# A change to a kernel

A Trainium2 kernel in Tile. Each change is traced through the code before it is run; then its result is given, and at the end why.

## The inputs

From the reference program:

~~~python
D_MODEL = 1024
BATCH = 1
SEQ = 512
DEPTH = 1
CTX_LEN = 256
GRID_W = 64
N_HEADS = 8
HEAD_DIM = 64
V_DIM = 2 * HEAD_DIM
QK_WIDTH = N_HEADS * 2 * HEAD_DIM
ATTN_WIDTH = N_HEADS * V_DIM
POOL_WINDOWS = (2, 4, 8, 16)
POOL_GROUPS = len(POOL_WINDOWS)
POOL_GROUP_DIM = 128
POOL_WIDTH = POOL_GROUPS * POOL_GROUP_DIM
N_BRANCH = 2
D_FF = 2816
ROPE_BASE = 10000.0
ROPE_AXIS_DIM = HEAD_DIM // 2
Q_BLOCK = 128
N_MOD = 9
EPS = 1e-6
Q_OFF = 0
K_OFF = Q_OFF + QK_WIDTH
V_OFF = K_OFF + QK_WIDTH
P_OFF = V_OFF + ATTN_WIDTH
G_OFF = P_OFF + POOL_WIDTH
IN_COLS = G_OFF + N_BRANCH * D_MODEL
kernel_name = "hybrid_diffattn_pool_macaron_dit"
_drawn_inputs = setup_inputs
def setup_inputs(seed: int = 0) -> dict:
    key = jax.random.key(seed)
    ks = jax.random.split(key, 21)
    def nrm(k, shape, s):
        return jax.random.normal(k, shape, jnp.float32) * s
    return {
        "x": nrm(ks[0], (BATCH, SEQ, D_MODEL), 1.0),
        "c": nrm(ks[1], (BATCH, D_MODEL), 1.0),
        "ctx": nrm(ks[2], (BATCH, CTX_LEN, D_MODEL), 1.0),
        "c_ctx": nrm(ks[3], (D_MODEL,), 1.0),
        "w_mod": nrm(ks[4], (DEPTH, D_MODEL, N_MOD * D_MODEL), 0.5 * D_MODEL ** -0.5),
        "b_mod": nrm(ks[5], (DEPTH, N_MOD * D_MODEL), 0.01),
        "g_norm": 1.0 + nrm(ks[6], (DEPTH, 3, D_MODEL), 0.02),
        "w_ffn_gu": nrm(ks[7], (DEPTH, 2, D_MODEL, 2 * D_FF), D_MODEL ** -0.5),
        "w_ffn_down": nrm(ks[8], (DEPTH, 2, D_FF, D_MODEL), D_FF ** -0.5),
        "w_in": nrm(ks[9], (DEPTH, D_MODEL, IN_COLS), D_MODEL ** -0.5),
        "lambda_q1": nrm(ks[10], (DEPTH, HEAD_DIM), 0.1),
        "lambda_k1": nrm(ks[11], (DEPTH, HEAD_DIM), 0.1),
        "lambda_q2": nrm(ks[12], (DEPTH, HEAD_DIM), 0.1),
        "lambda_k2": nrm(ks[13], (DEPTH, HEAD_DIM), 0.1),
        "g_subln": 1.0 + nrm(ks[14], (DEPTH, V_DIM), 0.02),
        "w_pool": nrm(ks[15], (DEPTH, POOL_GROUPS, POOL_GROUP_DIM, POOL_GROUP_DIM), POOL_GROUP_DIM ** -0.5),
        "pool_scale": 1.0 + nrm(ks[16], (DEPTH, POOL_WIDTH), 0.02),
        "w_branch_attn": nrm(ks[17], (DEPTH, ATTN_WIDTH, D_MODEL), ATTN_WIDTH ** -0.5),
        "w_branch_pool": nrm(ks[18], (DEPTH, POOL_WIDTH, D_MODEL), POOL_WIDTH ** -0.5),
        "w_out": nrm(ks[19], (DEPTH, D_MODEL, D_MODEL), D_MODEL ** -0.5),
        "g_final": 1.0 + nrm(ks[20], (D_MODEL,), 0.02),
    }
def setup_inputs(seed=0):
    import zlib
    import numpy as np
    out = dict(_drawn_inputs(seed))
    spreads = {}
    factors = {'b_mod': 5.408,
     'g_norm': 8.0,
     'lambda_q1': 200.0,
     'lambda_k1': 2.924,
     'lambda_q2': 50.704,
     'lambda_k2': 26.168,
     'g_subln': 200.0,
     'pool_scale': 69.341,
     'g_final': 27.467}
    for name, (base, spread) in spreads.items():
        noise = np.random.default_rng([zlib.crc32(name.encode()), seed]).standard_normal(out[name].shape)
        drawn = base * np.exp(spread * noise) if base else spread * noise
        out[name] = jnp.asarray(drawn.astype(out[name].dtype))
    for name, factor in factors.items():
        out[name] = (out[name] * factor).astype(out[name].dtype)
    return out
~~~

## The kernel

This version passes the check below.

~~~python
from collections import deque
from contextlib import ExitStack
import numpy as np
import concourse.bass as bass
import concourse.tile as tile
from concourse import mybir
from concourse._compat import with_exitstack
F32 = mybir.dt.float32
F32R = mybir.dt.float32r
AF = mybir.ActivationFunctionType
ALU = mybir.AluOpType
AX = mybir.AxisListType
PSUM = bass.MemoryType.PSUM
P = 128
D = 1024
KT = D // P
SEQ = 512
CTX = 256
KEYS = SEQ + CTX
FF = 2816
NJ = FF // P
HEADS = 8
WINDOWS = (2, 4, 8, 16)
GRID_W = 64
EPS = 1e-6
OUT_SCALE = 0.8
CHUNKS = (4, 4, 4, 4, 2, 4)
PARTS = 4
FILL_0, FILL_A, FILL_B = 3.9, 2.6, 2.6
Q_COL, K_COL, V_COL, U_COL, G_COL = 0, 1024, 2048, 3072, 3584
V_W = U_COL - V_COL
def shape_constants():
    t = np.arange(SEQ)
    row, col = t // GRID_W, t % GRID_W
    half = 16
    freqs = np.float32(10000.0) ** (-np.arange(half, dtype=np.float32) / np.float32(half))
    cs = np.zeros((2, P, SEQ), np.float32)
    for d in range(P):
        pos = row if (d % 64) < 32 else col
        ang = pos.astype(np.float32) * freqs[d % 16]
        cs[0, d] = np.cos(ang)
        cs[1, d] = np.sin(ang) * np.float32(-1.0 if d % 32 < 16 else 1.0)
    edge = np.zeros((len(WINDOWS), 16), np.float32)
    for g, w in enumerate(WINDOWS):
        lo = np.clip(t - w // 2, 0, SEQ)
        hi = np.clip(t + w - w // 2, 0, SEQ)
        r = np.float32(w) / (hi - lo).astype(np.float32)
        edge[g] = np.concatenate([r[:8], r[-8:]])
    edge = np.ascontiguousarray(np.broadcast_to(edge, (P,) + edge.shape))
    return {"rope": np.ascontiguousarray(cs.transpose(1, 0, 2)), "edge": edge,
            "ident": np.eye(P, dtype=np.float32)}
class Filler:
    def __init__(self):
        self.queue = deque()
        self.debt = 0.0
    def add(self, gen):
        self.queue.append(gen)
    def run(self, us):
        us += self.debt
        while us > 0 and self.queue:
            try:
                us -= next(self.queue[0])
            except StopIteration:
                self.queue.popleft()
        self.debt = us if self.queue else 0.0
    def finish(self, gen):
        while gen in self.queue:
            for _ in self.queue[0]:
                pass
            self.queue.popleft()
        self.debt = 0.0
@with_exitstack
def tile_layer(ctx: ExitStack, tc: tile.TileContext, a: dict, out: bass.AP):
    nc = tc.nc
    pool = lambda name, stack=ctx, **kw: stack.enter_context(
        tc.tile_pool(name=name, reuse_waits="tile", **kw))
    cst = pool("cst", bufs=1)
    wts = pool("wts", bufs=4)
    tmp = pool("tmp", bufs=8)
    hp = pool("hp", bufs=1)
    xo = pool("xo", bufs=1)
    dr = ctx.enter_context(tc.tile_pool(name="dr", bufs=1, space=bass.MemoryType.DRAM))
    LAT, CX = 0, 1
    def f32(ap):
        return ap.bitcast(F32)
    def scratch(n=512):
        t = tmp.tile([P, 512], F32, name="tmp")
        return t[:, 0:n]
    def split(hi, lo, src, lo_engine=None):
        nc.scalar.activation(out=hi, in_=src, func=AF.Copy)
        (lo_engine or nc.vector).tensor_tensor(out=lo, in0=src, in1=f32(hi), op=ALU.subtract)
    def weights(src, lo_engine=None):
        _, k, n = src.shape
        raw = wts.tile([P, 1024], F32, name="w_raw", bufs=3)
        hi = wts.tile([P, 1024], F32R, name="w_hi")
        lo = wts.tile([P, 1024], F32R, name="w_lo")
        v = lambda t: t[:, 0:k * n].rearrange("p (k n) -> p k n", n=n)
        nc.sync.dma_start(out=v(raw), in_=src)
        split(hi[:, 0:k * n], lo[:, 0:k * n], raw[:, 0:k * n], lo_engine)
        return v(hi), v(lo)
    def mm3(outs, wh, wl, acts, start, stop):
        for o, (ah, al) in zip(outs, acts):
            nc.tensor.matmul(out=o, lhsT=wh, rhs=ah, start=start, stop=False)
            nc.tensor.matmul(out=o, lhsT=wh, rhs=al, start=False, stop=False)
        for o, (ah, al) in zip(outs, acts):
            nc.tensor.matmul(out=o, lhsT=wl, rhs=ah, start=False, stop=stop)
        return sum(o.shape[-1] for o in outs) * 3 / 2400.0
    ident = cst.tile([P, P], F32, name="ident")
    c_col, bm_col, gn_col, gf_col, pscale_col, sub_col, NV = 0, 16, 88, 112, 120, 124, 125
    vecs = cst.tile([P, NV], F32, name="vecs")
    nc.sync.dma_start(out=vecs, in_=a["vecs"])
    vec = lambda c: vecs[:, c:c + 1]
    ones = cst.tile([P, P], F32, name="ones")
    nc.vector.memset(ones, 1.0)
    mean_w = cst.tile([P, P], F32, name="mean_w")
    nc.vector.memset(mean_w, 1.0 / D)
    eps = cst.tile([P, 1], F32, name="eps")
    nc.vector.memset(eps, EPS)
    eps_o = cst.tile([P, 1], F32, name="eps_o")
    nc.vector.memset(eps_o, EPS * 2.0 ** -16)
    cond = cst.tile([P, KT, 32], F32, name="cond")
    nc.vector.memset(cond, 0.0)
    dummy = cst.tile([P, 1], F32, name="dummy")
    psum_stack = ExitStack()
    psum = {"ring": pool("ps_a", psum_stack, bufs=7, space=PSUM)}
    ps_m = pool("ps_m", psum_stack, bufs=1, space=PSUM)
    def bank(n=512):
        t = psum["ring"].tile([P, 512], F32, name="ps")
        return t[:, 0:n]
    def table(func, after):
        nc.scalar.activation(out=dummy, in_=after[:, 0:1], func=func, scale=0.0, bias=eps)
    table(AF.Silu, eps)
    for s in range(2):
        nc.scalar.activation(out=cond[:, :, s], in_=vecs[:, c_col + 8 * s:c_col + 8 * s + 8], func=AF.Silu)
    gsub = cst.tile([P, 1], F32, name="gsub")
    nc.vector.tensor_scalar(out=gsub, in0=vec(sub_col), scalar1=OUT_SCALE * 2.0 ** -8, scalar2=None, op0=ALU.mult)
    edge = cst.tile([P, 4, 16], F32, name="edge")
    nlam = cst.tile([P, 1], F32, name="nlam")
    def lambdas():
        lrow = scratch(256).rearrange("p (a b) -> p a b", b=64)
        nc.sync.dma_start(out=lrow, in_=a["lams"].broadcast_to([P, 4, 64]))
        lp = scratch(128).rearrange("p (a b) -> p a b", b=64)
        nc.vector.tensor_tensor(out=lp, in0=lrow[:, 0::2, :], in1=lrow[:, 1::2, :], op=ALU.mult)
        ls = cst.tile([P, 2], F32, name="ls")
        nc.vector.tensor_reduce(out=ls, in_=lp, axis=AX.X, op=ALU.add)
        nc.scalar.activation(out=ls, in_=ls, func=AF.Exp)
        nc.vector.tensor_tensor(out=nlam, in0=ls[:, 1:2], in1=ls[:, 0:1], op=ALU.subtract)
        nc.vector.tensor_scalar(out=nlam, in0=nlam, scalar1=-0.2, scalar2=None, op0=ALU.add)
    mods = cst.tile([P, 72, 2], F32, name="mods")
    class StartMods:
        def __init__(self, part):
            self.part, self.tiles = part, {}
        def load(self, kt):
            wm = sw.tile([P, 2, 4, W0], F32, name="wm")
            nc.sync.dma_start(out=wm, in_=a["wm0"][self.part][:, kt:kt + 2].rearrange("p k h (l w) -> p k (h l) w", w=W0))
            for q in range(2):
                self.tiles[kt + q] = wm[:, q]
        def step(self, kt):
            if kt == 0:
                self.acc = ps_m.tile([P, 512], F32, name="acc")
            for j in range(4):
                nc.tensor.matmul(out=self.acc[32 * j:32 * j + 32, 0:W0], lhsT=cond[:, kt, :],
                                 rhs=self.tiles[kt][:, j, :], start=(kt == 0), stop=(kt == KT - 1))
        def finish(self):
            row = scratch(W0)
            nc.vector.tensor_copy(out=row, in_=self.acc[:, 0:W0])
            tp = bank(P)
            nc.tensor.transpose(out=tp, in_=row, identity=ident)
            b0 = 2 * self.part
            nc.vector.tensor_tensor(
                out=mods[:, 0:2 * KT].rearrange("p (h b) s -> p h b s", h=2)[:, :, b0:b0 + 2, :],
                in0=tp.rearrange("p (h l c) -> p h l c", h=2, l=2)[:, :, :, 0:2],
                in1=vecs[:, bm_col:bm_col + 2 * KT].rearrange("p (h b) -> p h b", h=2)[:, :, b0:b0 + 2]
                .unsqueeze(3).broadcast_to([P, 2, 2, 2]), op=ALU.add)
    class Mod:
        def __init__(self, i, pool_, streams, after=None):
            self.i, self.pool, self.streams, self.after = i, pool_, streams, after
        def step(self, kt):
            if kt % 2 == 0:
                self.wm = self.pool.tile([P, 2, D], F32, name="wm")
                if self.after is not None:
                    nc.gpsimd.tensor_copy(out=self.wm[:, 0, 0:1], in_=self.after)
                nc.gpsimd.dma_start(out=self.wm, in_=a["wm"][self.i - 2, kt // 2])
            if kt == 0:
                self.acc = [self.pool.tile([P, D], F32, name="macc", bufs=3) for _ in self.streams]
            for s, acc in zip(self.streams, self.acc):
                wm, c = self.wm[:, kt % 2], cond[:, kt, s:s + 1]
                if kt:
                    nc.vector.scalar_tensor_tensor(out=acc, in0=wm, scalar=c, in1=acc, op0=ALU.mult, op1=ALU.add)
                else:
                    nc.vector.tensor_scalar(out=acc, in0=wm, scalar1=c, scalar2=None, op0=ALU.mult)
        def finish(self):
            n, w = len(self.streams), D // 4
            ps = ps_m.tile([P, 512], F32, name="acc")[:, 0:n * w]
            for s in range(n):
                for j in range(4):
                    nc.tensor.matmul(out=ps[32 * j:32 * j + 32, s * w:(s + 1) * w], lhsT=ones[:, 0:32],
                                     rhs=self.acc[s][:, j * w:(j + 1) * w], start=True, stop=True)
            row = scratch(n * w)
            nc.scalar.activation(out=row, in_=ps, func=AF.Copy)
            tp = bank(n * 8)
            for c in range(2 * n):
                nc.tensor.matmul(out=tp[:, 4 * c:4 * c + 4], lhsT=row[:, c * P:(c + 1) * P], rhs=ident[:, 0::32],
                                 start=True, stop=True)
            b = slice(8 * self.i, 8 * self.i + 8)
            for s in range(n):
                nc.vector.tensor_tensor(
                    out=mods[:, b, s].rearrange("p (l c) -> p l c", c=2),
                    in0=tp[:, 8 * s:8 * s + 8].rearrange("p (c l) -> p l c", c=2),
                    in1=vecs[:, bm_col:][:, b].rearrange("p (l c) -> p l c", c=2), op=ALU.add)
    def mod(i, kt, s):
        return mods[:, 8 * i + kt, s:s + 1]
    def scale_vec(i, norm, kts=range(KT), ns=2):
        n = len(kts)
        t = mods[:, 8 * i + kts[0]:8 * i + kts[0] + n, 0:ns]
        g = vecs[:, gn_col + 8 * norm + kts[0]:gn_col + 8 * norm + kts[0] + n]
        nc.vector.scalar_tensor_tensor(out=t, in0=t, scalar=1.0, in1=g.unsqueeze(2).broadcast_to([P, n, ns]),
                                       op0=ALU.add, op1=ALU.mult)
    def gate_vec(i, ns=2):
        t = mods[:, 8 * i:8 * i + 8, 0:ns]
        nc.vector.tensor_scalar(out=t, in0=t, scalar1=0.5, scalar2=None, op0=ALU.mult)
    def square_acc(acc, x, first):
        if first:
            nc.scalar.activation(out=acc, in_=x, func=AF.Square)
        else:
            sq = scratch(x.shape[-1])
            nc.scalar.activation(out=sq, in_=x, func=AF.Square)
            nc.vector.tensor_tensor(out=acc, in0=acc, in1=sq, op=ALU.add)
    def spread(cols):
        n = cols.shape[-1]
        o = bank(n * P)
        for t in range(n):
            nc.tensor.transpose(out=o[:, t * P:(t + 1) * P], in_=cols[:, t:t + 1].broadcast_to([P, P]), identity=ident)
        return o
    def norm_rows(acc):
        n = acc.shape[-1]
        m = bank(n)
        nc.tensor.matmul(out=m, lhsT=mean_w, rhs=acc, start=True, stop=True)
        r = scratch(n)
        nc.scalar.activation(out=r, in_=m, func=AF.Sqrt, bias=eps)
        nc.vector.reciprocal(out=r, in_=r)
        return r
    def norm_apply(x, r, scale, shift, hi, lo, use_pool):
        t = scratch(x.shape[-1])
        nc.vector.scalar_tensor_tensor(out=t, in0=x, scalar=scale, in1=r, op0=ALU.mult, op1=ALU.mult)
        if use_pool:
            nc.scalar.activation(out=t, in_=t, func=AF.Identity, bias=shift)
            split(hi, lo, t, nc.gpsimd)
        else:
            nc.scalar.activation(out=hi, in_=t, func=AF.Identity, bias=shift)
            nc.vector.scalar_tensor_tensor(out=lo, in0=t, scalar=shift, in1=f32(hi), op0=ALU.add, op1=ALU.subtract)
    class Norm:
        def __init__(self, acc, xs, x0, s, scale_i, shift_i, h):
            self.acc, self.xs, self.x0, self.s, self.scale_i, self.shift_i, self.h = acc, xs, x0, s, scale_i, shift_i, h
        def stats(self):
            self.r = norm_rows(self.acc)
        def apply(self, kts, use_pool=True):
            x0, n, s = self.x0, self.acc.shape[-1], self.s
            for kt in kts:
                norm_apply(self.xs[kt][:, x0:x0 + n], self.r, mod(self.scale_i, kt, s), mod(self.shift_i, kt, s),
                           self.h[kt][:, 0, x0:x0 + n], self.h[kt][:, 1, x0:x0 + n], use_pool)
        def inserts(self, first):
            r = {first: self.stats}
            later = KT - 1 - first
            for q in range(later):
                kts = range(KT * q // later, KT * (q + 1) // later)
                r[first + 1 + q] = lambda kts=kts: self.apply(kts)
            return r
    hl = [hp.tile([P, 2, SEQ], F32R, name=f"hl{k}") for k in range(KT)]
    def stream_tile():
        t = xo.tile([P, KT, SEQ], F32, name="xo")
        return t, [t[:, k, :] for k in range(KT)]
    xl_all, xl = stream_tile()
    hctx_stack = ExitStack()
    hcp = pool("hcp", hctx_stack, bufs=1, side="right")
    HCW = CTX + 8
    hc_new = lambda: [hcp.tile([P, 2, HCW], F32R, name=f"hc{k}")[:, :, 0:CTX] for k in range(KT)]
    hc = hc_new()
    def h_act(h, kt, t0, t1):
        return h[kt][:, 0, t0:t1], h[kt][:, 1, t0:t1]
    class Hidden:
        def __init__(self, w_gu, j, apool, streams):
            self.w_gu, self.j, self.apool, self.streams = w_gu, j, apool, streams
            self.w = [None, None]
            self.ps = [None, None]
        def prepare(self, part):
            self.w[part] = weights(self.w_gu[part * NJ + self.j, 0])
        def products(self, part, kts, which=None):
            if self.w[part] is None:
                self.prepare(part)
            if self.ps[part] is None:
                self.ps[part] = [bank(n) for _, _, n in self.streams]
            wh, wl = self.w[part]
            idx = range(len(self.streams)) if which is None else which
            us = 0
            for kt in kts:
                us += mm3([self.ps[part][i] for i in idx], wh[:, kt, :], wl[:, kt, :],
                          [h_act(self.streams[i][0], kt, self.streams[i][1], self.streams[i][1] + self.streams[i][2])
                           for i in idx], kt == 0, kt == KT - 1)
            return us
        def close(self):
            total = sum(n for _, _, n in self.streams)
            self.hi = self.apool.tile([P, total], F32R, name="act_hi")
            self.lo = self.apool.tile([P, total], F32R, name="act_lo")
            off = 0
            for i, (_, _, n) in enumerate(self.streams):
                g = scratch(n)
                nc.scalar.activation(out=g, in_=self.ps[0][i], func=AF.Silu)
                nc.vector.tensor_tensor(out=g, in0=g, in1=self.ps[1][i], op=ALU.mult)
                split(self.hi[:, off:off + n], self.lo[:, off:off + n], g)
                off += n
            return self
        def all(self, between=None):
            self.products(0, range(KT))
            if between:
                between()
            self.products(1, range(KT))
            return self.close()
    no_after = lambda *_: None
    def ffn_down(w_down, j0, acts, spans, after=no_after, held=None, lo_engine=None):
        n = len(acts)
        held = {} if held is None else held
        for i in range(KT):
            i0 = i - i % 2
            if i0 not in held:
                held[i0] = weights(w_down[i0 // 2, 0, :, j0:j0 + n], lo_engine)
            wh, wl = held[i0]
            ws = slice((i - i0) * P, (i - i0 + 1) * P)
            outs = [bank(s[1]) for s in spans]
            for k in range(n):
                mm3(outs, wh[:, k, ws], wl[:, k, ws],
                    [(acts[k].hi[:, o:o + m], acts[k].lo[:, o:o + m]) for o, m, *_ in spans],
                    k == 0, k == n - 1)
            for po, (o, m, xs, x0, gate_i, s) in zip(outs, spans):
                xa = xs[i][:, x0:x0 + m]
                nc.vector.scalar_tensor_tensor(out=xa, in0=po, scalar=mod(gate_i, i, s), in1=xa,
                                               op0=ALU.mult, op1=ALU.add)
                after(i, s, x0, xa)
            yield i
    def run(gen, inserts=None):
        for i in gen:
            if inserts and i in inserts:
                inserts[i]()
    def ffn_chunks(w_gu, w_dn, apool, streams, spans, first, between, last):
        j, prev = 0, None
        for ci, nj in enumerate(CHUNKS):
            acts = []
            for jj in range(nj):
                acts.append(first.pop(0) if first else Hidden(w_gu, j + jj, apool, streams).all(between))
                if between:
                    between(ci, jj)
                if prev and (jj == nj - 1 if ci == len(CHUNKS) - 1 else jj == 0):
                    run(ffn_down(w_dn, *prev, spans))
            prev = (j, acts)
            j += nj
        last(*prev)
    class Stats:
        def __init__(self):
            self.acc = {}
        def __call__(self, i, s, x0, xa):
            if i == 0:
                self.acc[s, x0] = scratch(xa.shape[-1])
            square_acc(self.acc[s, x0], xa, i == 0)
    ffn_stack = ExitStack()
    xcp = pool("xcp", ffn_stack, bufs=1)
    xc_all = xcp.tile([P, KT, CTX], F32, name="xc")
    xc = [xc_all[:, k, :] for k in range(KT)]
    start_stack = ExitStack()
    sp = pool("sp", start_stack, bufs=4)
    W0 = D // (2 * PARTS)
    sw = pool("sw", start_stack, bufs=3 * PARTS)
    nc.sync.dma_start(out=xc_all, in_=a["cT"])
    for hf in range(2):
        ks = slice(4 * hf, 4 * hf + 4)
        nc.sync.dma_start(out=xl_all[:, ks], in_=a["xT"][:, ks])
    nc.scalar.dma_start(out=ident, in_=a["ident"])
    first_groups = [StartMods(p) for p in range(PARTS)]
    for kt in range(0, KT, 2):
        first_groups[0].load(kt)
    ssq = cst.tile([P, 6], F32, name="ssq")
    ss = bank(6)
    sqs = {}
    for s, xs, n in ((CX, xc, CTX), (LAT, xl, SEQ)):
        acc = sp.tile([P, n], F32, name=f"sq{s}", bufs=1)
        for kt in range(KT):
            if kt == 0:
                nc.scalar.activation(out=acc, in_=xs[kt], func=AF.Square)
            else:
                sq = sp.tile([P, SEQ], F32, name="sq")[:, 0:n]
                nc.scalar.activation(out=sq, in_=xs[kt], func=AF.Square)
                nc.vector.tensor_tensor(out=acc, in0=acc, in1=sq, op=ALU.add)
        for t in range(n // P):
            i = 2 * (1 - s) + t
            nc.tensor.matmul(out=ss[:, i:i + 1], lhsT=acc[:, t * P:(t + 1) * P], rhs=mean_w[:, 0:1], start=True, stop=True)
    nc.scalar.activation(out=ssq, in_=ss, func=AF.Sqrt, bias=eps)
    nc.vector.reciprocal(out=ssq, in_=ssq)
    rs = {}
    for s, i0, n in ((CX, 0, 2), (LAT, 2, 4)):
        rs[s] = scratch(n * P)
        nc.scalar.activation(out=rs[s], in_=spread(ssq[:, i0:i0 + n]), func=AF.Copy)
    w_gu1, w_dn1 = a["gu"][0], a["dn"][0]
    both = [(hl, 0, SEQ), (hc, 0, CTX)]
    KP = KT // PARTS
    first = [Hidden(w_gu1, j, None, both) for j in range(2)]
    early = [(first[0], 0), (first[0], 1), (first[1], 0)]
    for kt in range(KT):
        first_groups[0].step(kt)
    first_groups[0].finish()
    for p in range(PARTS):
        kts = range(p * KP, (p + 1) * KP)
        if p < len(early):
            early[p][0].prepare(early[p][1])
        if p + 1 < PARTS:
            for kt in range(0, KT, 2):
                first_groups[p + 1].load(kt)
        scale_vec(1, 0, kts)
        for kt in kts:
            for s, xs, h in ((CX, xc, hc), (LAT, xl, hl)):
                norm_apply(xs[kt], rs[s], mod(1, kt, s), mod(0, kt, s), h[kt][:, 0, :], h[kt][:, 1, :], False)
        pieces = [(u, kt) for n, u in enumerate(early) if n <= p for kt in (range((p + 1) * KP) if n == p else kts)]
        pieces.sort(key=lambda q: q[1])
        if p + 1 < PARTS:
            g = first_groups[p + 1]
            for kt in range(KT):
                for (h_, part), k in pieces[len(pieces) * kt // KT:len(pieces) * (kt + 1) // KT]:
                    h_.products(part, [k])
                g.step(kt)
            g.finish()
        else:
            for (h_, part), k in pieces:
                h_.products(part, [k])
    start_stack.close()
    modp = pool("modp", ffn_stack, bufs=2)
    actp = pool("actp", ffn_stack, bufs=7)
    for h_ in first:
        h_.apool = actp
    first[0].close()
    first[1].products(1, range(KT))
    first[1].close()
    pending = []
    for i in range(2, 9):
        m = Mod(i, modp, (LAT, CX) if i < 5 else (LAT,), hl[KT - 1][:, 0, 0:1].bitcast(F32) if i == 2 else None)
        pending += [(m.step, kt) for kt in range(KT)] + [(m.finish,)]
    def between(ci=None, jj=None):
        for _ in range(2 if ci is None or ci or jj == 1 else 1):
            if pending:
                f, *arg = pending.pop(0)
                f(*arg)
        if (ci, jj) == (1, 0):
            gate_vec(2)
        if (ci, jj) == (len(CHUNKS) - 1, 0):
            assert not pending
            scale_vec(4, 1)
            scale_vec(7, 2, ns=1)
            gate_vec(8, 1)
            nc.sync.dma_start(out=edge, in_=a["edge"])
            lambdas()
    def last1(j0, acts):
        nonlocal hl, hc
        hl = [hp.tile([P, 2, SEQ], F32R, name=f"hl{k}") for k in range(KT)]
        hc = hc_new()
        st, held = Stats(), {}
        run(ffn_down(w_dn1, j0, acts, [(SEQ, CTX, xc, 0, 2, CX)], st, held, nc.gpsimd), {1: lambda: table(AF.Sqrt, st.acc[CX, 0])})
        run(ffn_down(w_dn1, j0, acts, [(0, 256, xl, 0, 2, LAT)], st, held),
            Norm(st.acc[CX, 0], xc, 0, CX, 4, 3, hc).inserts(1))
        run(ffn_down(w_dn1, j0, acts, [(256, 256, xl, 256, 2, LAT)], st, held),
            Norm(st.acc[LAT, 0], xl, 0, LAT, 4, 3, hl).inserts(1))
        return Norm(st.acc[LAT, 256], xl, 256, LAT, 4, 3, hl)
    norm_last = []
    ffn_chunks(w_gu1, w_dn1, actp, both, [(0, SEQ, xl, 0, 2, LAT), (SEQ, CTX, xc, 0, 2, CX)],
               first, between, lambda *p: norm_last.append(last1(*p)))
    x_dram = dr.tile([KT, P, SEQ], F32, name="x_dram")
    psum_stack.close()
    ffn_stack.close()
    psum_att = ExitStack()
    psum["ring"] = pool("ps_b", psum_att, bufs=4, space=PSUM)
    ps_s = pool("ps_s", psum_att, bufs=2, space=PSUM)
    att = ExitStack()
    rp = pool("rp", att, bufs=1)
    vp = pool("vp", att, bufs=12)
    qp = pool("qp", att, bufs=2)
    ep = pool("ep", att, bufs=4)
    pp = pool("pp", att, bufs=1)
    sm = pool("sm", att, bufs=4)
    rope = rp.tile([P, 2, SEQ], F32, name="rope")
    nc.sync.dma_start(out=rope, in_=a["rope"])
    swap = [(i + 16) % 32 for i in range(32)]
    top, bot = slice(0, 64), slice(64, 128)
    def in_unit(col):
        return a["wi"][col // P - (V_W // P if col >= U_COL else 0), 0]
    def projection(col, streams, done, lo_engine=None):
        wh, wl = weights(in_unit(col), lo_engine)
        outs = []
        for h, t0, n in streams:
            o = bank(n)
            outs.append(o)
            for kt in range(KT):
                us = mm3([o], wh[:, kt, :], wl[:, kt, :], [h_act(h, kt, t0, t0 + n)], kt == 0, kt == KT - 1)
                if kt == KT - 1:
                    done(len(outs) - 1, o)
                yield us
    def rotate(src, eng):
        sh = scratch()
        nc.vector.stream_shuffle(sh, src, swap)
        eng.tensor_tensor(out=sh, in0=sh, in1=rope[:, 1, :], op=ALU.mult)
        t = scratch()
        nc.vector.tensor_tensor(out=t, in0=src, in1=rope[:, 0, :], op=ALU.mult)
        eng.tensor_tensor(out=t, in0=t, in1=sh, op=ALU.add)
        return t
    qk, v = {}, {}
    def keys(hd):
        k = qp.tile([P, 2, KEYS], F32R, name="k")
        qk.setdefault(hd, {})["k"] = k
        off = nc.gpsimd if hd else nc.vector
        def done(i, o):
            sl = slice(0, CTX) if i == 0 else slice(CTX, KEYS)
            t, eng = (o, nc.vector) if i == 0 else (rotate(o, off), off)
            split(k[top, 0, sl], k[bot, 0, sl], t[top], eng)
            split(k[bot, 1, sl], k[top, 1, sl], t[bot], eng)
        yield from projection(K_COL + hd * P, [(hc, 0, CTX), (hl, 0, SEQ)], done, off)
    def queries(hd):
        q = qp.tile([P, 2, SEQ], F32R, name="q")
        ql = qp.tile([P, SEQ], F32R, name="ql")
        qk.setdefault(hd, {}).update(q=q, ql=ql)
        off = nc.gpsimd if hd else nc.vector
        def done(i, o):
            t = rotate(o, off)
            nc.vector.tensor_scalar(out=t, in0=t, scalar1=0.125, scalar2=None, op0=ALU.mult)
            for c, own, other in ((0, top, bot), (1, bot, top)):
                split(q[own, c, :], ql[own, :], t[own], off)
                nc.scalar.activation(out=q[other, c, :], in_=t[own], func=AF.Copy)
        yield from projection(Q_COL + hd * P, [(hl, 0, SEQ)], done, off)
    def values(quarter):
        parts = [weights(a["wv"][quarter, i], nc.gpsimd if quarter else nc.vector) for i in range(2)]
        v[quarter] = []
        for t in range(6):
            h, t0 = (hc, t * P) if t < 2 else (hl, (t - 2) * P)
            o = bank(256)
            for kt in range(KT):
                hh, hlo = h_act(h, kt, t0, t0 + P)
                vh, vl = (w[:, kt % 4, :] for w in parts[kt // 4])
                nc.tensor.matmul(out=o, lhsT=hh, rhs=vh, start=(kt == 0), stop=False)
                nc.tensor.matmul(out=o, lhsT=hh, rhs=vl, start=False, stop=False)
                nc.tensor.matmul(out=o, lhsT=hlo, rhs=vh, start=False, stop=(kt == KT - 1))
                if kt == KT - 1:
                    vh = vp.tile([P, 256], F32R, name="v_hi")
                    vl = vp.tile([P, 256], F32R, name="v_lo")
                    split(vh, vl, o)
                    v[quarter].append((vh, vl))
                if kt % 2:
                    yield 0.65
    v0 = values(0)
    for _ in range(8):
        next(v0)
    norm_last[0].stats()
    for kt in range(KT):
        next(v0)
        norm_last[0].apply([kt])
    nc.sync.dma_start(out=x_dram.rearrange("k p t -> p k t"), in_=xl_all)
    table(AF.Exp, norm_last[0].r)
    _, o_raw = stream_tile()
    def part_of(gen, n):
        for _ in range(n):
            yield next(gen)
    fill = Filler()
    for g in (v0, keys(0), queries(0)):
        for _ in g:
            pass
    need = {}
    for hd in range(1, HEADS):
        for g in (keys(hd), queries(hd)):
            fill.add(g)
            need[hd] = g
        if hd % 2:
            vg = values((hd + 1) // 2) if hd + 1 < HEADS else None
        if vg:
            fill.add(part_of(vg, 12))
    u_ps = {}
    us = []
    PAD = 8
    def pool_windows(g, u):
        w = WINDOWS[g]
        cur, ln, step = u, SEQ + 2 * PAD, 1
        while step < w:
            nxt = hcp.tile([P, SEQ + 2 * PAD], F32, name=f"hc{4 + (g % 2) * 2 + (0 if step in (1, 4) else 1)}")
            nc.gpsimd.tensor_tensor(out=nxt[:, 0:ln - step], in0=cur[:, 0:ln - step], in1=cur[:, step:ln], op=ALU.add)
            cur, ln, step = nxt, ln - step, 2 * step
        b0 = PAD - w // 2
        for c0, e0 in ((0, 0), (SEQ - 8, 8)):
            cs_ = slice(b0 + c0, b0 + c0 + 8)
            nc.vector.tensor_tensor(out=cur[:, cs_], in0=cur[:, cs_], in1=edge[:, g, e0:e0 + 8], op=ALU.mult)
        u = u[:, PAD:PAD + SEQ]
        nc.vector.scalar_tensor_tensor(out=u, in0=cur[:, b0:b0 + SEQ], scalar=1.0 / w, in1=u,
                                       op0=ALU.mult, op1=ALU.subtract)
        return u
    def u_proj(g):
        def done(i, o):
            u = hcp.tile([P, SEQ + 2 * PAD], F32, name=f"hc{g}")
            nc.vector.memset(u[:, 0:PAD], 0.0)
            nc.vector.memset(u[:, PAD + SEQ:], 0.0)
            nc.scalar.activation(out=u[:, PAD:PAD + SEQ], in_=o, func=AF.Copy)
            us.append(pool_windows(g, u))
        yield from projection(U_COL + g * P, [(hl, 0, SEQ)], done, nc.gpsimd)
    def scores(hd, qi):
        q, ql, k = qk[hd]["q"], qk[hd]["ql"], qk[hd]["k"]
        qs = slice(qi * P, (qi + 1) * P)
        st = sm.tile([P, 8], F32, name="st")
        e = []
        for c, own in ((0, top), (1, bot)):
            s = ps_s.tile([P, 2, 512], F32, name="sc")
            for n in range(2):
                ks = slice(n * 384, (n + 1) * 384)
                nc.tensor.matmul(out=s[:, n, 0:384], lhsT=q[:, c, qs], rhs=k[:, c, ks], start=True, stop=False)
                nc.tensor.matmul(out=s[:, n, 0:384], lhsT=ql[own, qs], rhs=k[own, c, ks], start=False, stop=True)
            s = s[:, :, 0:384]
            mx = st[:, c:c + 1]
            nc.vector.tensor_reduce(out=mx, in_=s, axis=AX.XY, op=ALU.max, negate=True)
            ec = ep.tile([P, 2, 384], F32, name="e")
            nc.scalar.activation(out=ec, in_=s, func=AF.Exp, bias=mx, accum_out=st[:, 2 + c:3 + c])
            e.append(ec)
        nc.vector.reciprocal(out=st[:, 4:6], in_=st[:, 2:4])
        nc.vector.tensor_tensor(out=st[:, 6:7], in0=st[:, 5:6], in1=nlam, op=ALU.mult)
        nc.scalar.activation(out=e[1], in_=e[1], func=AF.Copy, scale=st[:, 6:7])
        nc.vector.scalar_tensor_tensor(out=e[0], in0=e[0], scalar=st[:, 4:5], in1=e[1], op0=ALU.mult, op1=ALU.add)
        return e[0].rearrange("p a b -> p (a b)")
    pt = {}
    def flip(hd, qi, prob):
        if qi % 2 == 0:
            for n, kk in (("a", 4), ("b", 2)):
                pt[n] = (pp.tile([P, kk, 256], F32R, name=f"p{n}_hi"), pp.tile([P, kk, 256], F32R, name=f"p{n}_lo"))
        c0 = (qi % 2) * P
        for n, k0, kk in (("a", 0, 4), ("b", 4, 2)):
            tp = bank(kk * P)
            for j in range(kk):
                nc.tensor.transpose(out=tp[:, j * P:(j + 1) * P], in_=prob[:, (k0 + j) * P:(k0 + j + 1) * P],
                                    identity=ident)
            hi, lo = (t[:, :, c0:c0 + P] for t in pt[n])
            split(hi, lo, tp.rearrange("p (k q) -> p k q", q=P))
    def attend(hd, half):
        ve = (hd % 2) * P
        o = bank(256)
        for t in range(6):
            vh, vl = v[hd // 2][t]
            ph, pl = pt["a"] if t < 4 else pt["b"]
            mm3([o], vh[:, ve:ve + P], vl[:, ve:ve + P], [(ph[:, t % 4, :], pl[:, t % 4, :])], t == 0, t == 5)
        nc.vector.tensor_scalar(out=o_raw[hd][:, half * 256:(half + 1) * 256], in0=o, scalar1=2.0 ** 66,
                                scalar2=-2.0 ** 66, op0=ALU.min, op1=ALU.max)
    osum = cst.tile([P, HEADS, 4], F32, name="osum")
    def head_squares(hd):
        sq = scratch()
        nc.scalar.activation(out=sq, in_=o_raw[hd], func=AF.Square, scale=2.0 ** -8)
        ss = bank(4)
        for t in range(4):
            nc.tensor.matmul(out=ss[:, t:t + 1], lhsT=sq[:, t * P:(t + 1) * P], rhs=ones[:, 0:1], start=True, stop=True)
        nc.vector.tensor_copy(out=osum[:, hd, :], in_=ss)
    def head_scale(h0, h1):
        ss = osum[:, h0:h1, :]
        r = cst.tile([P, HEADS, 4], F32, name="orms")[:, 0:h1 - h0, :]
        nc.scalar.activation(out=r, in_=ss, func=AF.Sqrt, scale=1.0 / P, bias=eps_o)
        nc.vector.reciprocal(out=r, in_=r)
        nc.vector.scalar_tensor_tensor(out=ss, in0=ss, scalar=2.0 ** 112, in1=r, op0=ALU.is_lt, op1=ALU.mult)
    def head_norm(hd):
        o = o_raw[hd]
        nc.vector.scalar_tensor_tensor(out=o, in0=o, scalar=gsub, in1=spread(osum[:, hd, :]), op0=ALU.mult, op1=ALU.mult)
    prev = None
    fill.run(FILL_0)
    for hd in range(HEADS):
        if hd:
            fill.finish(need[hd])
        if hd == HEADS - 1:
            for g in range(4):
                fill.add(u_proj(g))
        for qi in range(4):
            prob = scores(hd, qi)
            fill.run(FILL_A)
            if prev:
                flip(*prev)
                fill.run(FILL_B)
                if prev[1] % 2:
                    attend(prev[0], prev[1] // 2)
            if hd and qi == 1:
                head_squares(hd - 1)
            if hd == HEADS - 1 and qi == 3:
                head_scale(0, HEADS - 1)
            prev = (hd, qi, prob)
    while fill.queue:
        fill.run(100)
    flip(*prev)
    def mm_group(wsrc, acts):
        wh, wl = weights(wsrc)
        o = bank()
        k = len(acts)
        for kt in range(k):
            mm3([o], wh[:, kt, :], wl[:, kt, :], [acts[kt]], kt == 0, kt == k - 1)
        return o
    def gates(i, dst):
        hact = [h_act(hl, kt, 0, SEQ) for kt in range(KT)]
        for b in range(2):
            nc.scalar.activation(out=dst[b], in_=mm_group(in_unit(G_COL + b * D + i * P), hact), func=AF.Sigmoid)
        return dst
    sig = {0: gates(0, [scratch(), scratch()])}
    attend(HEADS - 1, 1)
    for hd in range(HEADS - 1):
        head_norm(hd)
    att.close()
    psum_att.close()
    psum["ring"] = pool("ps_c", bufs=8, space=PSUM)
    br = ExitStack()
    def pair(n, p=None):
        p = p or yp
        return p.tile([P, SEQ], F32R, name=f"{n}_hi"), p.tile([P, SEQ], F32R, name=f"{n}_lo")
    yp4 = pool("yp4", br, bufs=1)
    pin = []
    for g in range(4):
        t = pair(f"y{4 + g}", yp4)
        split(*t, us[g])
        pin.append(t)
    hctx_stack.close()
    op = pool("op", br, bufs=1)
    yp = pool("yp", br, bufs=1)
    sgp = pool("sgp", br, bufs=3)
    head_squares(HEADS - 1)
    head_scale(HEADS - 1, HEADS)
    oh = [(op.tile([P, SEQ], F32R, name=f"o_hi{k}"), op.tile([P, SEQ], F32R, name=f"o_lo{k}")) for k in range(HEADS)]
    new_sig = lambda: [sgp.tile([P, SEQ], F32, name=f"sg{b}") for b in range(2)]
    sig[1] = gates(1, new_sig())
    head_norm(HEADS - 1)
    for k in range(HEADS):
        split(*oh[k], o_raw[k])
    wph, wpl = weights(a["wpool"])
    po = []
    for g in range(4):
        o = bank()
        mm3([o], wph[:, g, :], wpl[:, g, :], [pin[g]], True, True)
        t = scratch()
        nc.vector.tensor_scalar(out=t, in0=o, scalar1=vec(pscale_col + g), scalar2=None, op0=ALU.mult)
        po.append(pair(f"po{g}"))
        split(*po[g], t)
    sig[2] = gates(2, new_sig())
    xl_all, xl = stream_tile()
    nc.sync.dma_start(out=xl_all, in_=x_dram.rearrange("k p t -> p k t"))
    ys = []
    for i in range(KT):
        sa, sp_ = sig.pop(i)
        p_ps = mm_group(a["wp"][i, 0], po)
        nc.vector.tensor_tensor(out=sp_, in0=sp_, in1=p_ps, op=ALU.mult)
        a_ps = mm_group(a["wa"][i, 0], oh)
        nc.vector.tensor_tensor(out=sa, in0=sa, in1=a_ps, op=ALU.mult)
        nc.vector.tensor_tensor(out=sa, in0=sa, in1=sp_, op=ALU.add)
        ys.append(pair(f"y{i}", yp4 if i >= 4 else yp))
        split(*ys[i], sa)
        if i + 3 < KT:
            sig[i + 3] = gates(i + 3, new_sig())
    hl = [hp.tile([P, 2, SEQ], F32R, name=f"hl{k}") for k in range(KT)]
    st = Stats()
    def merge_out(t0):
        for i in range(KT):
            wh, wl = weights(a["wo"][i, 0], nc.gpsimd if i % 2 else nc.vector)
            o = bank(256)
            for kt in range(KT):
                mm3([o], wh[:, kt, :], wl[:, kt, :], [tuple(y[:, t0:t0 + 256] for y in ys[kt])], kt == 0, kt == KT - 1)
            xa = xl[i][:, t0:t0 + 256]
            nc.vector.scalar_tensor_tensor(out=xa, in0=o, scalar=mod(5, i, LAT), in1=xa, op0=ALU.mult, op1=ALU.add)
            st(i, LAT, t0, xa)
            yield i
    run(merge_out(0), {4: lambda: table(AF.Sqrt, st.acc[LAT, 0])})
    run(merge_out(256), Norm(st.acc[LAT, 0], xl, 0, LAT, 7, 6, hl).inserts(0))
    br.close()
    ap2 = pool("ap2", bufs=8)
    fp = pool("fp", bufs=2)
    w_gu2, w_dn2 = a["gu"][1], a["dn"][1]
    lat = [(hl, 0, SEQ)]
    first = [Hidden(w_gu2, j, ap2, [(hl, 0, 256), (hl, 256, 256)]) for j in range(2)]
    norm_last = Norm(st.acc[LAT, 256], xl, 256, LAT, 7, 6, hl)
    first[0].products(0, range(KT), [0])
    norm_last.stats()
    first[0].products(1, range(KT), [0])
    norm_last.apply(range(KT))
    first[1].products(0, range(KT), [0])
    table(AF.Silu, norm_last.r)
    for h_, part in ((first[0], 0), (first[0], 1)):
        h_.products(part, range(KT), [1])
    first[0].close()
    first[1].products(0, range(KT), [1])
    first[1].products(1, range(KT))
    first[1].close()
    class Final:
        def __init__(self, t0, st):
            self.t0, self.st, self.xg, self.tp = t0, st, {}, {}
        def __call__(self, i, s, x0, xa):
            self.st(i, s, x0, xa)
            xg = fp.tile([P, 256], F32, name=f"xg{i}")
            nc.vector.tensor_scalar(out=xg, in0=xa, scalar1=vec(gf_col + i), scalar2=None, op0=ALU.mult)
            self.xg[i] = xg
        def flip(self, i):
            for tt in range(2):
                if i % 4 == 0:
                    self.tp[tt, i // 4] = bank()
                nc.tensor.transpose(out=self.tp[tt, i // 4][:, (i % 4) * P:(i % 4 + 1) * P],
                                    in_=self.xg[i][:, tt * P:(tt + 1) * P], identity=ident)
        def scale(self):
            acc = self.st.acc[LAT, self.t0]
            m = bank(2)
            for tt in range(2):
                nc.tensor.matmul(out=m[:, tt:tt + 1], lhsT=acc[:, tt * P:(tt + 1) * P], rhs=mean_w[:, 0:1],
                                 start=True, stop=True)
            r = fp.tile([P, 2], F32, name="fr")
            nc.scalar.activation(out=r, in_=m, func=AF.Sqrt, bias=eps)
            nc.vector.reciprocal(out=r, in_=r)
            for hf in range(2):
                for tt in range(2):
                    res = fp.tile([P, 512], F32, name=f"res{hf}{tt}")
                    if tt:
                        nc.scalar.activation(out=res, in_=self.tp[tt, hf], func=AF.Copy, scale=r[:, tt:tt + 1])
                    else:
                        nc.vector.tensor_scalar(out=res, in0=self.tp[tt, hf], scalar1=r[:, tt:tt + 1], scalar2=None,
                                                op0=ALU.mult)
                    tok = self.t0 + tt * P
                    (nc.scalar if tt else nc.sync).dma_start(out=out[tok:tok + P, hf * 512:(hf + 1) * 512], in_=res)
    def last2(j0, acts):
        st, held = Stats(), {}
        f = [Final(0, st), Final(256, st)]
        run(ffn_down(w_dn2, j0, acts, [(0, 256, xl, 0, 8, LAT)], f[0], held),
            {i: (lambda i=i: (f[0].flip(i - 1), i == 1 and table(AF.Sqrt, st.acc[LAT, 0]))) for i in range(1, KT)})
        steps = {i: (lambda i=i: f[1].flip(i - 1)) for i in range(3, KT)}
        steps[0] = lambda: (f[0].flip(KT - 1), f[0].scale())
        steps[2] = lambda: (f[1].flip(0), f[1].flip(1))
        run(ffn_down(w_dn2, j0, acts, [(256, 256, xl, 256, 8, LAT)], f[1], held), steps)
        f[1].flip(KT - 1)
        f[1].scale()
    ffn_chunks(w_gu2, w_dn2, ap2, lat, [(0, SEQ, xl, 0, 8, LAT)], first, None, last2)
def lay_out(v):
    def units(w, k, n):
        r, c = w.shape
        return w.reshape(r // (k * P), k, P, c // n, n).transpose(3, 0, 2, 1, 4)
    def rows(t):
        return t.reshape(-1, P)
    w_mod, w_in = v["w_mod"][0], v["w_in"][0]
    w0 = D // PARTS
    vecs = [v["c"][0], v["c_ctx"], v["b_mod"][0], v["g_norm"][0], v["g_final"], v["pool_scale"][0], v["g_subln"][0]]
    r = {
        "xT": v["x"][0].T.reshape(KT, P, SEQ).transpose(1, 0, 2),
        "cT": v["ctx"][0].T.reshape(KT, P, CTX).transpose(1, 0, 2),
        "vecs": np.concatenate([rows(t) for t in vecs]).T,
        "lams": np.stack([v[n][0] for n in ("lambda_q1", "lambda_k1", "lambda_q2", "lambda_k2")])[None],
        "wm0": w_mod[:, 0:2 * D].reshape(KT, P, 2, PARTS, w0).transpose(3, 1, 0, 2, 4),
        "wm": units(w_mod[:, 2 * D:], 2, D),
        "gu": np.stack([units(w, KT, P) for w in v["w_ffn_gu"][0]]),
        "dn": np.stack([units(w, NJ, 2 * P) for w in v["w_ffn_down"][0]]),
        "wi": units(np.concatenate([w_in[:, :V_COL], w_in[:, U_COL:]], axis=1), KT, P),
        "wv": units(w_in[:, V_COL:U_COL], 4, 2 * P),
        "wa": units(v["w_branch_attn"][0], KT, P),
        "wp": units(v["w_branch_pool"][0], 4, P),
        "wo": units(v["w_out"][0], KT, P),
        "wpool": v["w_pool"][0].transpose(1, 0, 2),
    }
    r.update(shape_constants())
    return {n: np.ascontiguousarray(t) for n, t in r.items()}
def kernel(**inputs):
    import concourse.bacc as bacc
    from concourse.bass_utils import run_bass_kernel_spmd
    nc = bacc.Bacc("TRN2", target_bir_lowering=False, num_devices=1)
    arrays = lay_out({n: np.asarray(t) for n, t in inputs.items()})
    aps = {n: nc.dram_tensor(f"in_{n}", v.shape, mybir.dt.from_np(v.dtype), kind="ExternalInput").ap()
           for n, v in arrays.items()}
    out = nc.dram_tensor("out", (1, SEQ, D), F32, kind="ExternalOutput").ap()
    with tile.TileContext(nc, schedule_with_timeline_sim=True) as tc:
        tile_layer(tc, aps, out[0])
    r = run_bass_kernel_spmd(nc, [{f"in_{n}": v for n, v in arrays.items()}], core_ids=[0])
    return r.results[0]["out"]
~~~

## The check

Each version is built for the chip and then run in the instruction-level simulator with its race detector on. The run must end, and the outputs must be finite and agree with the reference within bounds. A version can fail by a data race, a semaphore race, a deadlock, NaN or inf, wrong values, a read of memory that it has not written, or a refusal by the build. The simulator fills memory that was never written with NaN and refuses most reads of bytes that still belong to an earlier tile. Tile gives a tile its slot at its first write; tiles of one tag take their slots in the order in which the code first writes them, while other ready work may be reordered; a deadlock over slots is found when the kernel is built. The race detector takes semaphore waits and drains, with what follows from them, as order. Queue order serves between TensorE's matmuls and transposes, except in the row-tile case below; on another engine it does not order a compute instruction's write after an earlier compute instruction's read, whatever the distance. It also counts as data races, when nothing orders them, two engines on one PSUM bank and 32-partition quadrant, reads included; two matmuls from different row tiles of one tiling mode into one bank and quadrant; and two Pool instructions in which different Q7 cores both read or both write the same 16 partitions, the cores being counted from each operand's start partition. A wait on an engine's compute instruction covers its earlier compute instructions. Most reads of SBUF or PSUM bytes last written under another tensor's name are refused, padding included.

## Change 1, to the kernel above

~~~diff
--- before.py
+++ after.py
@@ -147,6 +147,9 @@
         nc.vector.tensor_tensor(out=nlam, in0=ls[:, 1:2], in1=ls[:, 0:1], op=ALU.subtract)
         nc.vector.tensor_scalar(out=nlam, in0=nlam, scalar1=-0.2, scalar2=None, op0=ALU.add)
     mods = cst.tile([P, 72, 2], F32, name="mods")
+    half = cst.tile([P, 48], F32, name="half")
+    nc.vector.memset(half, 0.0)
+    nc.vector.memset(half[:, 16:32], 1.0)
     class StartMods:
         def __init__(self, part):
             self.part, self.tiles = part, {}
@@ -189,25 +192,27 @@
                     nc.vector.scalar_tensor_tensor(out=acc, in0=wm, scalar=c, in1=acc, op0=ALU.mult, op1=ALU.add)
                 else:
                     nc.vector.tensor_scalar(out=acc, in0=wm, scalar1=c, scalar2=None, op0=ALU.mult)
+        def total(self):
+            n, w = len(self.streams), D // 4
+            ps = ps_m.tile([P, 512], F32, name="acc")[:, 0:w]
+            for j in range(4):
+                for s in range(n):
+                    nc.tensor.matmul(out=ps[32 * j:32 * j + 32, :], lhsT=half[:, 16 - 16 * s:48 - 16 * s],
+                                     rhs=self.acc[s][:, j * w:(j + 1) * w], start=(s == 0), stop=(s == n - 1))
+            self.row = scratch(w)
+            nc.scalar.activation(out=self.row, in_=ps, func=AF.Copy)
         def finish(self):
-            n, w = len(self.streams), D // 4
-            ps = ps_m.tile([P, 512], F32, name="acc")[:, 0:n * w]
-            for s in range(n):
-                for j in range(4):
-                    nc.tensor.matmul(out=ps[32 * j:32 * j + 32, s * w:(s + 1) * w], lhsT=ones[:, 0:32],
-                                     rhs=self.acc[s][:, j * w:(j + 1) * w], start=True, stop=True)
-            row = scratch(n * w)
-            nc.scalar.activation(out=row, in_=ps, func=AF.Copy)
-            tp = bank(n * 8)
-            for c in range(2 * n):
-                nc.tensor.matmul(out=tp[:, 4 * c:4 * c + 4], lhsT=row[:, c * P:(c + 1) * P], rhs=ident[:, 0::32],
-                                 start=True, stop=True)
-            b = slice(8 * self.i, 8 * self.i + 8)
-            for s in range(n):
-                nc.vector.tensor_tensor(
-                    out=mods[:, b, s].rearrange("p (l c) -> p l c", c=2),
-                    in0=tp[:, 8 * s:8 * s + 8].rearrange("p (c l) -> p l c", c=2),
-                    in1=vecs[:, bm_col:][:, b].rearrange("p (l c) -> p l c", c=2), op=ALU.add)
+            n = len(self.streams)
+            tp = bank(8 * n)
+            for c in range(2):
+                nc.tensor.matmul(out=tp[:, 4 * n * c:4 * n * (c + 1)], lhsT=self.row[:, c * P:(c + 1) * P],
+                                 rhs=ident[:, 0::32 // n], start=True, stop=True)
+            b = 8 * self.i
+            nc.vector.tensor_tensor(
+                out=mods[:, b:b + 8, 0:n].rearrange("p (l c) s -> p l c s", c=2),
+                in0=tp.rearrange("p (c l s) -> p l c s", c=2, s=n),
+                in1=vecs[:, bm_col + b:bm_col + b + 8].rearrange("p (l c) -> p l c", c=2).unsqueeze(3)
+                .broadcast_to([P, 4, 2, n]), op=ALU.add)
     def mod(i, kt, s):
         return mods[:, 8 * i + kt, s:s + 1]
     def scale_vec(i, norm, kts=range(KT), ns=2):
@@ -350,7 +355,7 @@
                 if between:
                     between(ci, jj)
                 if prev and (jj == nj - 1 if ci == len(CHUNKS) - 1 else jj == 0):
-                    run(ffn_down(w_dn, *prev, spans))
+                    run(ffn_down(w_dn, *prev, spans), between and {2: between, 5: between})
             prev = (j, acts)
             j += nj
         last(*prev)
@@ -440,9 +445,10 @@
     pending = []
     for i in range(2, 9):
         m = Mod(i, modp, (LAT, CX) if i < 5 else (LAT,), hl[KT - 1][:, 0, 0:1].bitcast(F32) if i == 2 else None)
-        pending += [(m.step, kt) for kt in range(KT)] + [(m.finish,)]
+        pending += [(m.step, kt) for kt in range(KT)] + [(m.total,), (m.finish,)]
+    early_done = lambda: len(pending) <= 60
     def between(ci=None, jj=None):
-        for _ in range(2 if ci is None or ci or jj == 1 else 1):
+        for _ in range(2 if early_done() or jj == 1 or ci == 1 else 1):
             if pending:
                 f, *arg = pending.pop(0)
                 f(*arg)
~~~

### Trace

**1. Hunks in order.**
- Hunk 1 adds `half`, `[P, 48]` F32 in `cst`, with two `nc.vector.memset` calls.
- Hunk 2 splits `Mod.finish` in two. `total` touches the `ps_m` bank "acc", the `macc` tiles and a `tmp` slot kept as `self.row`. `finish` touches one ring bank, `ident`, `vecs` and `mods`.
- Hunk 3 makes `ffn_chunks` pass inserts `{2: between, 5: between}` to the inner `ffn_down`.
- Hunk 4 makes ten pending entries per `Mod`, adds `early_done`, and changes the pop count.

**2. Does `half` fit and hold the right values?** The tightest moment is `modp` with `actp`, so it is summed in bytes per partition, each tile rounded up to 32.
- `cst`: ident, vecs, ones and mean_w 2048; eps and eps_o 64; cond 1024; dummy and gsub 64; edge 256; nlam and ls 64; mods 576; ssq 32; osum and orms 256; half 192. Total 4576.
- wts 45056, tmp 16384, hp 32768, xo 16384, hcp 8·2112 = 16896, xcp 8192.
- modp 16384 + 12288, actp 7·2·3072 = 43008.

The total is 211936. The Trainium skill gives about 208 KiB usable on trn2 once the descriptor scratch is taken off, about 212,800 bytes. So about 900 bytes remain after adding 192. In attention, 132064 + 77952 = 210016 also fits.

The first memset writes all 48 columns and the second overwrites 16..31 on the same engine. They overlap inside one tracked tile, and Tile derives that write-after-write dependency. Every column is written before a matmul reads it.

**3. Does `total` compute both streams?** With n=2 and w=256, take j=0.
- s=0 uses `half[:, 16:48]`: ones in its first 16 columns, zeros in the last 16, `start=True, stop=False`. Partitions 0..15 get the sum of stream 0 and 16..31 get zeros.
- s=1 uses `half[:, 0:32]`: zeros, then ones, `start=False, stop=True`. Partitions 16..31 gain the sum of stream 1 and 0..15 gain zero.

j=3 lands in partitions 96..127 and reads `acc[s]` columns 768..1023.

Could one `start` wipe another open group? On the chip, `start` clears written-bits over bank × quadrants written, per the Trainium skill's PSUM page. Each j has its own quadrant, and s is the inner loop, so a group closes before the next opens. All four use K=128, so they are column tiles of one row tile, not different row tiles. For n=1, `start` and `stop` are both true, and rows 16..31 of each quadrant are a finite zero. The 256 columns read by the activation are written in all 128 partitions.

**4. Does `finish` pick the right rows?** `row[32j+16s, x]` holds element `j*256+x` of stream s. For n=2, `ident[:, 0::16]` has 8 columns, selecting partitions 0, 16, 32, …, which is (j, s) with s fastest. The output is `tp[:, 8c:8c+8]`, 8 columns, so shapes agree. For n=1, `ident[:, 0::32]` has 4 columns into `tp[:, 4c:4c+4]`.

So `tp[m, 4n*c + n*j + s]` is element `256j + 128c + m`, block 2j+c. The add writes `mods[:, b+2l+c, s]` from `"p (c l s) -> p l c s"`, with bias column `bm_col+b+2l+c`. These match for l=j.

The second product's `start` clears bits of the first's columns, not their data, and neither accumulates afterwards. The largest bias column is 16+64+7 = 87, inside the b_mod block. Each operand has three free dimensions; only `tp` lies in PSUM, so the VectorE input limit holds.

With n=1 only slot s=0 of blocks 5..8 is written. The readers are `scale_vec(7, 2, ns=1)`, `gate_vec(8, 1)` and `mod(…, LAT)`, so column 1 stays unread there.

**5. Is modulation 2 complete before `gate_vec(2)`?** There are 7·10 = 70 entries. Pops by hand:
- (0,0): 1, leaving 69. (0,1): 2, leaving 67.
- jj=2: bare call 1 and (0,2) 1, leaving 65.
- jj=3: 1 and 1, leaving 63.
- ci=1, jj=0: bare call 1, leaving 62; then `between(1, 0)` takes 2 through `ci == 1`, leaving 60.

Ten pops are exactly steps 0..7, `total` and `finish` of i=2. `gate_vec(2)` follows in the same call, after the loop. The first `ffn_down`, which reads `mod(2, …)`, is traced after it. The margin is zero, but the count is exact.

**6. Does the list empty before `assert not pending`?** From 60, `early_done()` is true and each call pops 2. The first down pass takes 4, leaving 56; (1,1) to (1,3) take 12, leaving 44. Chunk 2 takes 4 + 4 + 12 = 20, leaving 24. Chunk 3 takes 20, leaving 4. Chunk 4, jj=0, takes 4, leaving 0. The assertion at (5, 0) holds, and `scale_vec(4, 1)`, `scale_vec(7, …)` and `gate_vec(8, 1)` run after all seven `finish` calls. Later inserts find an empty list; their `(None, None)` matches neither special case. In the second feed-forward, `between and {…}` gives None, which `run` tests.

**7. Can slots deadlock?** `self.row` might be held across many scratch allocations. The first `total` and `finish` are pops 9 and 10, both in `between(1, 0)`. Every later call takes an even pair from 10, so pops 19/20, 29/30 and so on also fall together. No other `tmp` tile comes between.

For the ring: inside `Hidden.all`, two banks of part 0 are open and `tp` is a third of seven. At an insert after `yield i`, that iteration's `outs` have already been read by the traced VectorE adds. The `ps_m` tile is released by the copy to `row`, traced before the next `total`.

For `macc`, with three buffers, i=2 uses slots 0 and 1, i=3 needs slots 2 and 0. Slot 0's last reader is a matmul of `total` for i=2, traced earlier. No waiter precedes its releaser.

**8. Do the inserts disturb the down pass?** They write `macc`, `wm`, one `tmp` row, one bank and a different block of `mods` from block 2. `ones` remains used by `head_squares`. The copy from the "acc" bank is ScalarE after TensorE; the dependency goes through the tile, and the next writer of that bank waits for its release. The `wm` loads keep their order and their `after` copy for i=2.

**9. Weighing.** No fault was met. The tightest points are the roughly 900 spare bytes and the tenth pop landing in `between(1, 0)`. The riskiest new access is the accumulating s=1 matmul over s=0's quadrant, closed by `start=(s == 0)` with s innermost. The forecast is that the version passes.

Verdict before the run: it passes the check (chance of passing: 91 in 100).

### Result

The version passed the check.

## Why change 1 passed

A near version read memory that it had not written, or went out of bounds:

~~~text
RuntimeError: Attempt to read data for sbuf tensor mods_99 (id: 17) accessed memory that's uninitialized
~~~

From that version to this one:

~~~diff
--- before.py
+++ after.py
@@ -449,5 +449,5 @@
     early_done = lambda: len(pending) <= 60
     def between(ci=None, jj=None):
-        for _ in range(2 if early_done() or jj == 1 else 1):
+        for _ in range(2 if early_done() or jj == 1 or ci == 1 else 1):
             if pending:
                 f, *arg = pending.pop(0)
~~~

The easiest place to break is the pop count before `gate_vec(2)`. `[(m.total,), (m.finish,)]` makes ten entries per `Mod`, so block 2 of `mods` is written only by the tenth pop. `gate_vec(2)` runs in `between(1, 0)`, after its loop.

Chunk 0 takes 1, 2, 1+1 and 1+1, seven pops. The bare `between()` of chunk 1, jj=0, is the eighth. `between(1, 0)` takes two through `or ci == 1`, so `total` and `finish` of i=2 both run first, and 60 entries remain.

The near version lacked `or ci == 1`. With 62 entries left, `early_done()` was false and jj was 0, so that call popped only `total`. `gate_vec(2)` then read columns that `finish` had not yet written. The message names `mods` as uninitialized but not the reading instruction; likely it is `gate_vec(2)`, which is traced first.

The deciding rule comes from the code, where a read is traced after the write it needs only if enough entries have been popped. The message shows that the simulator refuses the read otherwise.

The trace in hindsight. The forecast was right. Step 5 decided it: it counted ten pops and said "The margin is zero, but the count is exact", which recounting confirms, and the near version shows what one pop fewer does. Step 6 recounts as 56, 44, 24, 4 and 0, so the assertion holds. Step 2 recounts as 211936 bytes, leaving about 900, and 210016 in attention. Steps 3 and 4 agree with the code on rows, columns and bias. The pass settles in the check the doubts on space, slots and the s=1 accumulation; it is no proof for the chip. Step 9 ranked that accumulation as the riskiest access, with the tenth pop among its tightest points.

To carry over. When a change splits a queued job into more entries, recount the pops made before each fixed point that reads the job's result, including which branch of the pop count that very call takes.
